# A change to a kernel

A Trainium2 kernel in raw Bass. Each change is traced through the code before it is run; then its result is given, and at the end why.

## The inputs

From the reference program:

~~~python
D_MODEL = 1024
BATCH = 1
SEQ = 256
DEPTH = 2
CHUNK = 64
LOOKBACK_CHUNKS = 8
BAND = (LOOKBACK_CHUNKS + 1) * CHUNK
N_MIXERS = 2
N_HEADS = 16
HEAD_DIM = D_MODEL // N_HEADS
MAX_REL = 128
N_REL = 2 * MAX_REL + 1
SSM_GROUP = 16
SSM_GROUPS = D_MODEL // SSM_GROUP
SSM_STATE = 64
DT_MIN = 1e-3
DT_MAX = 1e-1
N_EXPERT_GROUPS = 4
EXPERTS_PER_GROUP = 8
N_EXPERTS = N_EXPERT_GROUPS * EXPERTS_PER_GROUP
TOP_K = 2
D_EXPERT = D_MODEL // 4
RMS_EPS = 1e-6
NEG_BIG = -1e30
kernel_name = "interleaved_chunkattn_s5_hiermoe"
_drawn_inputs = setup_inputs
def setup_inputs(seed: int = 0) -> dict:
    key = jax.random.key(seed)
    ks = jax.random.split(key, 24)
    n_attn = (DEPTH + 1) // 2
    n_ssm = DEPTH // 2
    D, F = D_MODEL, D_EXPERT
    nrm = jax.random.normal
    f32 = jnp.float32
    log_step = jax.random.uniform(ks[5], (n_ssm, SSM_GROUPS), f32,
                                  float(np.log(DT_MIN)), float(np.log(DT_MAX)))
    lam_im_base = jnp.pi * jnp.arange(SSM_STATE, dtype=f32)
    return {
        "x": nrm(ks[0], (BATCH, SEQ, D), f32),
        "norm_mix": 1.0 + 0.02 * nrm(ks[1], (DEPTH, D), f32),
        "norm_ffn": 1.0 + 0.02 * nrm(ks[2], (DEPTH, D), f32),
        "norm_final": 1.0 + 0.02 * nrm(ks[3], (D,), f32),
        "attn_w_qkv": nrm(ks[4], (n_attn, D, 3 * D), f32) * D ** -0.5,
        "attn_w_o": nrm(ks[6], (n_attn, D, D), f32) * D ** -0.5,
        "attn_rel_bias": 0.1 * nrm(ks[7], (n_attn, N_HEADS, N_REL), f32),
        "ssm_lambda_re": -0.5 + 0.01 * nrm(ks[8], (n_ssm, SSM_GROUPS, SSM_STATE), f32),
        "ssm_lambda_im": lam_im_base + 0.01 * nrm(ks[9], (n_ssm, SSM_GROUPS, SSM_STATE), f32),
        "ssm_log_step": log_step,
        "ssm_b_re": nrm(ks[10], (n_ssm, SSM_GROUPS, SSM_STATE, SSM_GROUP), f32) * (2 * SSM_GROUP) ** -0.5,
        "ssm_b_im": nrm(ks[11], (n_ssm, SSM_GROUPS, SSM_STATE, SSM_GROUP), f32) * (2 * SSM_GROUP) ** -0.5,
        "ssm_c_re": nrm(ks[12], (n_ssm, SSM_GROUPS, SSM_GROUP, SSM_STATE), f32) * SSM_STATE ** -0.5,
        "ssm_c_im": nrm(ks[13], (n_ssm, SSM_GROUPS, SSM_GROUP, SSM_STATE), f32) * SSM_STATE ** -0.5,
        "ssm_d": nrm(ks[14], (n_ssm, D), f32),
        "ssm_w_out": nrm(ks[15], (n_ssm, D, 2 * D), f32) * D ** -0.5,
        "moe_w_group_router": nrm(ks[16], (DEPTH, D, N_EXPERT_GROUPS), f32) * D ** -0.5,
        "moe_b_group_router": 0.01 * nrm(ks[17], (DEPTH, N_EXPERT_GROUPS), f32),
        "moe_w_expert_router": nrm(ks[18], (DEPTH, N_EXPERT_GROUPS, D, EXPERTS_PER_GROUP), f32) * D ** -0.5,
        "moe_b_expert_router": 0.01 * nrm(ks[19], (DEPTH, N_EXPERT_GROUPS, EXPERTS_PER_GROUP), f32),
        "moe_w_gate": nrm(ks[20], (DEPTH, N_EXPERTS, D, F), f32) * D ** -0.5,
        "moe_w_up": nrm(ks[21], (DEPTH, N_EXPERTS, D, F), f32) * D ** -0.5,
        "moe_w_down": nrm(ks[22], (DEPTH, N_EXPERTS, F, D), f32) * F ** -0.5,
    }
def setup_inputs(seed=0):
    import zlib
    import numpy as np
    out = dict(_drawn_inputs(seed))
    spreads = {}
    factors = {}
    for name, (base, spread) in spreads.items():
        noise = np.random.default_rng([zlib.crc32(name.encode()), seed]).standard_normal(out[name].shape)
        drawn = base * np.exp(spread * noise) if base else spread * noise
        out[name] = __import__('jax').numpy.asarray(drawn.astype(out[name].dtype))
    for name, factor in factors.items():
        out[name] = (out[name] * factor).astype(out[name].dtype)
    return out
~~~

## The kernel

This version passes the check below. Parts that the changes do not touch are left out, as marked.

~~~python
from contextlib import ExitStack
import numpy as np
import concourse.bass as bass
from concourse import mybir
F32 = mybir.dt.float32
F32R = mybir.dt.float32r
I32 = mybir.dt.int32
ALU = mybir.AluOpType
ACT = mybir.ActivationFunctionType
AX = mybir.AxisListType
P = 128
D = 1024
T = 256
TT = T // P
KT = D // P
H, HD = 16, 64
HP = H // 2
CH = 64
MAXREL = 128
NREL = 2 * MAXREL + 1
G, GC, NS = 64, 16, 64
ST = G * NS // P
NCH = T // CH
EG, EPG = 4, 8
E = EG * EPG
F = D // 4
FT = F // P
CAP = 64
WINDOWS = T // CAP
# ... lines 30 to 37 left out
REV = 2 * T - 1 - P
WCOL = D // RING
HPS = WCOL // P
UNITS = 6
GU = 2 * D * F // P
TURNS = (2, 4)
def trunk_program(nc, a, out):
    ctx = ExitStack()
    with ctx:
        base = (nc.sbuf_base + 63) // 64 * 64
        where = [base]
        def fixed(name, shape, dt=F32):
            n = int(np.prod(shape[1:])) * 4
            t = nc.alloc_sbuf_tensor_at(name, shape, dt, offset=where[0])
            where[0] += (n + 63) // 64 * 64
            return t
        def sem(name):
            return ctx.enter_context(nc.semaphore(name))
        ring = fixed("ring", [P, RING, SLOT])
        x = fixed("x", [P, TT, D])
        normw = fixed("normw", [P, D])
# ... lines 59 to 65 stand in the diff
        ident = fixed("ident", [P, P])
        before = fixed("before", [P, P])
        ones = fixed("ones", [P, P])
        slot_iota = fixed("slot_iota", [P, CAP])
        rev_e = fixed("rev_e", [P, E])
        rev_g = fixed("rev_g", [P, EG])
        small = fixed("small", [P, 12, TT])
        lam = fixed("lam", [ST, 2, P])
        logstep = fixed("logstep", [ST, 2])
        dskip = fixed("dskip", [P, KT])
        rank = fixed("rank", [P, TT, E])
        gates = fixed("gates", [P, TT, E])
        route = fixed("route", [P, 6, TT, E])
        glog = fixed("glog", [P, TT, NR])
        sel = fixed("sel", [P, TT, E])
        count_i = fixed("count_i", [P, 2], I32)
        sc = fixed("sc", [P, 14, ST])
        arena = where[0]
        def at(name, shape, off, dt=F32):
            return nc.alloc_sbuf_tensor_at(name, shape, dt, offset=arena + 4 * off)
        qk = at("qk", [P, 2, 4, T], 0)
        v = at("v", [P, 2, TT, WCOL], 2048)
        oT = at("oT", [P, KT, T], 3072)
# ... lines 89 to 101 left out
        pickT = at("pickT", [P, 2, T], 10752, F32R)
# ... lines 103 to 107 left out
        disc = at("disc", [ST, 12, P], 13856)
        b_blk = at("b_blk", [P, 2, ST, 2 * GC], 8192)
        c_raw = at("c_raw", [P, 2, KT, 2, NS], 8192)
        b_raw = at("b_raw", [P, 2, ST, GC], 12832)
        b_tmp = at("b_tmp", [P, 2, ST, GC], 13856)
        t_tmp = at("t_tmp", [P, ST * CH // 4], 14880)
        cosT = at("cosT", [P, ST, CH], 8192)
        sinT = at("sinT", [P, ST, CH], 12832)
        yT = at("yT", [P, KT, T], 0)
        decayT = at("decayT", [P, ST, CH], 2048)
        zb = at("zb", [P, 2, 2, 4 * T], 4096)
        qb = at("qb", [P, 2, 4 * T], 10240)
        sig = at("sig", [P, 2, WCOL], 14880)
        yb = at("yb", [P, 2, T], 12288)
        assert arena + 4 * 15392 <= nc.sbuf_usable_end, (arena, nc.sbuf_usable_end)
        ps = ctx.enter_context(nc.psum_tensor("ps", [P, 8, 512], F32))
# ... lines 124 to 128 left out
        const_ready, pool_chain = sem("const_ready"), sem("pool_chain")
        dve_chain = sem("dve_chain")
        slot_full = [sem(f"slot_full{s}") for s in range(RING)]
        down_full = [sem(f"down_full{s}") for s in range(RING)]
        slot_free = [sem(f"slot_free{s}") for s in range(RING)]
        ms_ready, rms_ready, xn_ready = sem("ms_ready"), sem("rms_ready"), sem("xn_ready")
        xh_ready, xl_ready = sem("xh_ready"), sem("xl_ready")
        tr_done, tr_evac = sem("tr_done"), sem("tr_evac")
        qkv_done, qkv_evac = sem("qkv_done"), sem("qkv_evac")
        step_ready, step_exp, ang_ready, ang_sin = (sem(n) for n in ("step_ready", "step_exp", "ang_ready", "ang_sin"))
        par_ready, par_turned, c_turned, b_ready, b_turned, par_evac = (
            sem(n) for n in ("par_ready", "par_turned", "c_turned", "b_ready", "b_turned", "par_evac"))
        den_ready, inv_ready, bT_evac = sem("den_ready"), sem("inv_ready"), sem("bT_evac")
        s_done, nmax_ready, exp_done, p_ready, pt_done, pt_evac_a = (
            sem(n) for n in ("s_done", "nmax_ready", "exp_done", "p_ready", "pt_done", "pt_evac_a"))
        o_done, o_evac = sem("o_done"), sem("o_evac")
        proj_done, proj_added = sem("proj_done"), sem("proj_added")
        logit_done, sel_ready, rank_done = (sem(n) for n in ("logit_done", "sel_ready", "rank_done"))
        glog_ready, gexp_done, e2_ready, e2_done = (sem(n) for n in ("glog_ready", "gexp_done", "e2_ready", "e2_done"))
        count_ready = sem("count_ready")
        bu_done, bu_used, q_ready, q_used, y_done, y_used, gelu_in, gelu_done = (
# ... lines 150 to 156 stand in the diff
                self.gath_done = sem(f"gath_done_{tag}")
                self.xg_evac = sem(f"xg_evac_{tag}")
                self.turn_done = sem(f"turn_done_{tag}")
                self.pt_evac = sem(f"pt_evac_{tag}")
                self.gslot_ready = sem(f"gslot_ready_{tag}")
                self.gu_done = sem(f"gu_done_{tag}")
                self.silu_done = sem(f"silu_done_{tag}")
                self.hid_ready = sem(f"hid_ready_{tag}")
                self.hT_done = sem(f"hT_done_{tag}")
                self.hT_evac = sem(f"hT_evac_{tag}")
                self.down_done = sem(f"down_done_{tag}")
                self.yh_done = sem(f"yh_done_{tag}")
                self.yl_done = sem(f"yl_done_{tag}")
                self.comb_done = sem(f"comb_done_{tag}")
                self.x_added = sem(f"x_added_{tag}")
                self.chain = sem(f"chain_{tag}")
                self.full = None
                self.dfull = None
        main = [MoeSems(f"l{i}") for i in range(2)]
        more = [MoeSems(f"more{i}") for i in range(2)]
# ... lines 177 to 193 left out
        def _(sp):
# ... lines 195 to 204 left out
            lo = bass.AP(tensor=rev_dram.tensor, offset=T - P, ap=[[1, P], [REV, H], [1, P]])
# ... lines 206 to 215 left out
            for layer in range(2):
# ... lines 217 to 223 left out
                sp.dma_start(router_b[:, layer, 0:EG],
                              a["moe_b_group_router"][layer].rearrange("(o g) -> o g", o=1).to_broadcast([P, EG]))\
                 .then_inc(small_loaded, 16)
                sp.dma_start(router_b[:, layer, EG:],
                              a["moe_b_expert_router"][layer].rearrange("(o g) e -> o (g e)", o=1).to_broadcast([P, E]))\
# ... lines 229 to 235 left out
            def gate_up(layer, e, s, full):
                for i, w in enumerate((wg, wu)):
                    src = w[:, bass.ds(E * layer + e, 1), :].rearrange("p o n -> p (o n)")
                    sp.dma_start(ring[:, s, i * n_mat:(i + 1) * n_mat], src).then_inc(full[s], 16)
            def down(layer, e, s, full):
                src = wd[:, bass.ds(E * layer + e, 1), :].rearrange("p o n -> p (o n)")
                sp.dma_start(ring[:, s, GU:SLOT], src).then_inc(full[s], 16)
            def experts(layer):
# ... lines 244 to 255 left out
                most = sp.value_load(count_i[0:1, layer:layer + 1], min_val=0, max_val=T)
# ... lines 257 to 288 left out
        def _(pool):
            pc = Chain(pool, pool_chain)
            def load_normw(i):
                pool.wait_ge(xn_ready, 2 * i)
                pool.dma_start(normw[:], norms[i].rearrange("(o d) -> o d", o=1).to_broadcast([P, D]))\
                    .then_inc(normw_loaded, 16)
            G_ = nc.gpsimd
            def discretise():
# ... lines 297 to 304 left out
                stepb = step.unsqueeze(2).to_broadcast([ST, 2, NS])
# ... lines 306 to 313 left out
                pc(G_.tensor_scalar(t1, cyc, MAGIC, None, ALU.add))
                pc(G_.tensor_scalar(cyc, t1, MAGIC, None, ALU.subtract))
                for part in (c1, c2, c3):
                    pc(G_.tensor_scalar(t1, cyc, part, None, ALU.mult))
                    pc(G_.tensor_tensor(ang, ang, t1, ALU.subtract))
# ... lines 319 to 321 left out
                pc(G_.tensor_tensor(t1, d[:, 6, :], t2, ALU.add))
                G_.tensor_scalar(d[:, 7, :], t1, -1.0, float(np.pi / 2), ALU.mult, ALU.add).then_inc(ang_ready, 1)
# ... lines 324 to 329 left out
                pc(G_.tensor_scalar(nre, t1, -1.0, None, ALU.add))
                pc(G_.tensor_tensor(t1, lr, lr, ALU.mult))
                pc(G_.tensor_tensor(t2, li, li, ALU.mult))
                G_.tensor_tensor(den, t1, t2, ALU.add).then_inc(den_ready, 1)
# ... lines 334 to 336 left out
                pc(G_.tensor_tensor(t1, t1, t2, ALU.add))
# ... lines 338 to 340 left out
                pc(G_.tensor_tensor(t1, t1, t2, ALU.subtract))
                G_.tensor_tensor(d[:, 1, :], t1, inv, ALU.mult).then_inc(par_ready, 1)
            def block_inputs():
# ... lines 344 to 346 left out
                fre = par[:, 0, :].unsqueeze(2).to_broadcast([P, ST, GC])
                fim = par[:, 1, :].unsqueeze(2).to_broadcast([P, ST, GC])
                for r, (fa, fb, op) in enumerate(((fre, fim, ALU.subtract), (fim, fre, ALU.add))):
                    pc(G_.tensor_tensor(b_tmp[:, 0], b_raw[:, 0], fa, ALU.mult))
                    pc(G_.tensor_tensor(b_tmp[:, 1], b_raw[:, 1], fb, ALU.mult))
                    for g2 in range(2):
                        part = slice(NS * g2, NS * (g2 + 1))
                        ins = G_.tensor_tensor(b_blk[part, r, :, GC * g2:GC * (g2 + 1)], b_tmp[part, 0], b_tmp[part, 1], op)
# ... lines 355 to 358 left out
            def tables():
# ... lines 360 to 362 left out
                pc(G_.memset(cosT[:, :, 0:1], 1.0))
                pc(G_.memset(sinT[:, :, 0:1], 0.0))
# ... lines 365 to 367 left out
                while m < CH:
                    parts = 2 if 2 * m == CH else 1
                    k = ST // parts
                    for h in range(parts):
                        mine = slice(k * h, k * (h + 1))
                        t = t_tmp[:, 0:k * m].rearrange("p (s m) -> p s m", m=m)
                        wcb = wc[:, mine].unsqueeze(2).to_broadcast([P, k, m])
                        wsb = ws[:, mine].unsqueeze(2).to_broadcast([P, k, m])
                        c0, s0 = cosT[:, mine, 0:m], sinT[:, mine, 0:m]
                        c1, s1 = cosT[:, mine, m:2 * m], sinT[:, mine, m:2 * m]
                        G_.tensor_tensor(c1, c0, wcb, ALU.mult).then_inc(pool_chain, 1)
                        G_.tensor_tensor(s1, s0, wcb, ALU.mult).then_inc(pool_chain, 1)
                        pc.n += 2
                        pc(G_.tensor_tensor(t, s0, wsb, ALU.mult))
                        pc(G_.tensor_tensor(c1, c1, t, ALU.subtract))
                        pc(G_.tensor_tensor(t, c0, wsb, ALU.mult))
                        pc(G_.tensor_tensor(s1, s1, t, ALU.add))
# ... lines 385 to 387 left out
                    pc(G_.tensor_tensor(wc, u1, u2, ALU.subtract))
                    pc(G_.tensor_scalar(ws, u3, 2.0, None, ALU.mult))
                    m *= 2
                G_.tensor_copy(u1, wc).then_inc(tables_ready, 1)
                pool.wait_ge(tables_ready, 1)
# ... lines 393 to 403 left out
            nc.gpsimd.iota(rev_g[:], pattern=[[-1, EG]], base=EG, channel_multiplier=0,
                           allow_small_or_imprecise_dtypes=True).then_inc(const_ready, 1)
            nc.gpsimd.memset(cT[:], 0.0).then_inc(const_ready, 1)
            load_normw(1)
            discretise()
            pool.wait_ge(xn_ready, 2 + 2)
            for r, name in enumerate(("ssm_c_re", "ssm_c_im")):
                for dup in range(2):
                    pool.dma_start(c_raw[:, r, :, dup, :], a[name][0].rearrange("(i g) c p -> (g c) i p", g=P // GC))\
                        .then_inc(craw_loaded, 16)
            for r, name in enumerate(("ssm_b_re", "ssm_b_im")):
                for g2 in range(2):
                    src = a[name][0].rearrange("(s g) p c -> g p s c", g=2)[g2]
                    pool.dma_start(b_raw[NS * g2:NS * (g2 + 1), r], src).then_inc(braw_loaded, 16)
            load_normw(2)
            block_inputs()
            tables()
            for o in range(KT):
                pool.wait_ge(z_ready, o + 1)
                def by_tile(ap):
# ... lines 424 to 434 stand in the diff
        @block.scalar
        def _(act):
            act.dma_start(rb_row[:], a["attn_rel_bias"][0]).then_inc(rb_loaded, 16)
            act.dma_start(normw[:], norms[0].rearrange("(o d) -> o d", o=1).to_broadcast([P, D]))\
               .then_inc(normw0_loaded, 16)
            act.wait_ge(rev_ready, 1)
            act.dma_start(rev_dram, rb_rev[:]).then_inc(rev_stored, 16)
            def norm_root(i):
                act.wait_ge(ms_ready, i + 1)
                nc.scalar.activation(small[:, 2, :], small[:, 1, :], ACT.Sqrt).then_inc(rms_ready, 1)
            def turn_evac(i):
                for g in range(4):
                    act.wait_ge(tr_done, 4 * i + g + 1)
                    nc.scalar.copy(xnT[:, 2 * g:2 * g + 2, :], ps[:, g % 2, :].rearrange("p (k t) -> p k t", k=2))\
                      .then_inc(tr_evac, 1)
            norm_root(0)
            turn_evac(0)
            def evac_qkv(u):
                s, c = divmod(u, UNITS)
                act.wait_ge(qkv_done, u + 1)
                src = ps[:, u % 3, 0:WCOL]
                dst = qk[:, s % 2, c, :] if c < 4 else v[:, s % 2, c - 4, :]
                if c < HPS:
                    dst = dst.rearrange("p (t q) -> p t q", t=TT)
                    src = src.rearrange("p (t q) -> p t q", t=TT)[:, :, ::-1]
                nc.scalar.copy(dst, src).then_inc(qkv_evac, 1)
            def exps(hp):
                act.wait_ge(nmax_ready, hp + 1)
                for h in range(2):
                    for qt in range(2):
                        w = slice(0, P) if qt == 0 else slice(P, 3 * P)
# ... lines 466 to 471 left out
            def evac_o(hp):
                act.wait_ge(o_done, hp + 1)
                nc.scalar.copy(oT[:, hp, :].rearrange("p (t q) -> p t q", t=TT),
                               ps[:, 7, 0:T].rearrange("p (t q) -> p t q", t=TT)[:, :, ::-1]).then_inc(o_evac, 1)
# ... lines 476 to 525 left out
            def layer_moe(layer):
# ... lines 527 to 541 left out
                most = act.value_load(count_i[0:1, layer:layer + 1], min_val=0, max_val=T)
# ... lines 543 to 567 left out
        def _(dve):
            lk = Chain(dve, dve_chain)
            V = nc.vector
            def norm(i):
                ss, ms, rt, r0, t0, t1, rs = (small[:, j, :] for j in (0, 1, 2, 3, 4, 5, 6))
                for tt in range(TT):
                    lk(V.tensor_tensor_reduce(out=xn[:, tt, :], in0=x[:, tt, :], in1=x[:, tt, :], scale=1.0, scalar=0.0,
                                              op0=ALU.mult, op1=ALU.add, accum_out=ss[:, tt:tt + 1]))
                V.tensor_scalar(ms, ss, 1.0 / D, EPS, ALU.mult, ALU.add).then_inc(ms_ready, 1)
# ... lines 577 to 580 left out
                lk(V.tensor_scalar(t0, t1, -0.5, 1.5, ALU.mult, ALU.add))
# ... lines 582 to 592 left out
            V.tensor_copy(rb_rev[:, 0:far], rb_row[:, NREL - 1:NREL].to_broadcast([H, far])).then_inc(rev_ready, 1)
# ... lines 594 to 596 left out
            for col in (P - CH, 3 * P - CH):
                lk(V.memset(bias[P - CH:P, :, col:col + CH], NEG))
            def att_norm(hp):
# ... lines 600 to 602 left out
                for qt, w in ((0, slice(0, P)), (1, slice(P, 3 * P))):
                    n = w.stop - w.start
                    V.tensor_tensor(s_sb[:, b, :, w], s_sb[:, b, :, w],
                                    stat[:, 2, b, :, qt:qt + 1].to_broadcast([P, 2, n]), ALU.mult).then_inc(p_ready, 1)
            def att_max(hp):
# ... lines 608 to 611 left out
                lk(V.scalar_tensor_tensor(out=s_sb[:, b], in0=ps[:, 3:5, 0:3 * P], scalar=HD ** -0.5,
                                          in1=bias[:, 2 * hp:2 * hp + 2, :], op0=ALU.mult, op1=ALU.add))
# ... lines 614 to 621 left out
            for u in range(2 * RING):
                s, tt = divmod(u, 2)
                dve.wait_ge(proj_done, u + 1)
                xs = x[:, tt, s * WCOL:(s + 1) * WCOL]
                V.tensor_tensor(xs, xs, ps[:, u % 2, 0:WCOL], ALU.add).then_inc(proj_added, 1)
# ... lines 627 to 629 left out
            def routing(layer):
                def bc(ap, n):
                    return ap.unsqueeze(2).to_broadcast([P, TT, n])
# ... lines 633 to 637 left out
                lk(V.tensor_tensor(glog[:], ps[:, 2, 0:TT * NR].rearrange("p (t n) -> p t n", t=TT),
                                   router_b[:, layer].unsqueeze(1).to_broadcast([P, TT, NR]), ALU.add))
                lk(V.tensor_reduce(v0.unsqueeze(2), gl, AX.X, ALU.max))
                V.tensor_tensor(r1[:, :, 0:EG], gl, bc(v0, EG), ALU.subtract).then_inc(glog_ready, 1)
                lk(V.tensor_tensor(r2[:, :, 0:EG], gl, bc(v0, EG), ALU.is_equal))
                lk(V.tensor_tensor(r3[:, :, 0:EG], r2[:, :, 0:EG], rev_g[:].unsqueeze(1).to_broadcast([P, TT, EG]), ALU.mult))
                lk(V.tensor_reduce(v1.unsqueeze(2), r3[:, :, 0:EG], AX.X, ALU.max))
                lk(V.tensor_tensor(r2[:, :, 0:EG], rev_g[:].unsqueeze(1).to_broadcast([P, TT, EG]), bc(v1, EG), ALU.is_equal))
                dve.wait_ge(gexp_done, layer + 1)
                lk(V.tensor_reduce(v1.unsqueeze(2), r0[:, :, 0:EG], AX.X, ALU.add))
                lk(V.reciprocal(v3, v1))
                lk(V.tensor_scalar(r3[:, :, 0:EG], r2[:, :, 0:EG], 1.0, -NEG, ALU.subtract, ALU.mult))
                for tt in range(TT):
                    hot = r2[:, tt, 0:EG].unsqueeze(2).to_broadcast([P, EG, EPG])
                    low = r3[:, tt, 0:EG].unsqueeze(2).to_broadcast([P, EG, EPG])
                    e4 = r4[:, tt, :].rearrange("p (g e) -> p g e", g=EG)
                    lk(V.tensor_tensor(e4, el[:, tt, :].rearrange("p (g e) -> p g e", g=EG), hot, ALU.mult))
                    lk(V.tensor_tensor(e4, e4, low, ALU.add))
                reve = rev_e[:].unsqueeze(1).to_broadcast([P, TT, E])
                def first_max(src, top, hot):
                    lk(V.tensor_reduce(top.unsqueeze(2), src, AX.X, ALU.max))
                    lk(V.tensor_tensor(r3, src, bc(top, E), ALU.is_equal))
                    lk(V.tensor_tensor(r1, r3, reve, ALU.mult))
                    lk(V.tensor_reduce(v0.unsqueeze(2), r1, AX.X, ALU.max))
                    lk(V.tensor_tensor(hot, reve, bc(v0, E), ALU.is_equal))
                first_max(r4, m1, r5)
                lk(V.scalar_tensor_tensor(out=r0, in0=r5, scalar=2.0 * NEG, in1=r4, op0=ALU.mult, op1=ALU.add))
                first_max(r0, v2, r2)
                V.tensor_tensor(v1, v2, m1, ALU.subtract).then_inc(e2_ready, 1)
                V.tensor_tensor(sel[:], r5, r2, ALU.add).then_inc(sel_ready, 1)
                dve.wait_ge(e2_done, layer + 1)
                lk(V.tensor_scalar(v0, v2, 1.0, None, ALU.add))
# ... lines 670 to 674 left out
                lk(V.tensor_tensor(gates[:], r0, r1, ALU.add))
                dve.wait_ge(rank_done, layer + 1)
                lk(V.tensor_scalar(r0, ps[:, 3, 0:TT * E].rearrange("p (t e) -> p t e", t=TT), 1.0, None, ALU.add))
                lk(V.tensor_tensor(r1, r0, sel[:], ALU.mult))
                lk(V.tensor_scalar(rank[:], r1, -1.0, None, ALU.add))
# ... lines 680 to 682 left out
            def make_pick(S, n, it):
                V.tensor_copy(gq[:], gates[:, :, bass.ds(QUAD * it, QUAD)]).then_inc(S.pick_ready, 1)
                for tt in range(TT):
                    rk = rank[:, tt, bass.ds(QUAD * it, QUAD)].unsqueeze(2).to_broadcast([P, QUAD, CAP])
                    V.tensor_tensor(pick[:, tt], slot_iota[:].unsqueeze(1).to_broadcast([P, QUAD, CAP]), rk,
                                    ALU.is_equal).then_inc(S.pick_ready, 1)
            def take_gslot(S, n):
                dve.wait_ge(S.turn_done, n + 1)
                for h in range(2):
                    part = slice(CAP * h, CAP * (h + 1))
                    V.tensor_copy(gslot[part, :], ps[part, 4, 256 + h:256 + h + 7:6]).then_inc(S.gslot_ready, 1)
# ... lines 694 to 698 left out
            def moe_dve(S, n, it, last):
# ... lines 700 to 705 left out
                for r in range(2):
                    dve.wait_ge(S.yh_done, 2 * n + r + 1)
                    V.scalar_tensor_tensor(out=yl[:, r, :].rearrange("p (b n) -> p b n", b=2), in0=ps[:, 6:8, :],
                                           scalar=gslot[:, r:r + 1],
                                           in1=yh[:, r, :].bitcast(F32).rearrange("p (b n) -> p b n", b=2),
                                           op0=ALU.mult, op1=ALU.subtract).then_inc(S.yl_done, 1)
                dve.wait_ge(S.yl_done, 2 * n + 2)
                if not last:
                    take_gslot(S, n + 1)
                for u in range(4):
                    tt, h = divmod(u, 2)
                    dve.wait_ge(S.comb_done, 4 * n + u + 1)
                    xs = x[:, tt, 512 * h:512 * (h + 1)]
                    V.tensor_tensor(xs, xs, ps[:, (0, 1, 6, 7)[u], :], ALU.add).then_inc(S.x_added, 1)
                dve.wait_ge(S.x_added, 4 * n + 8)
            def take_constants():
                dve.wait_ge(c_turned, 1)
                for r in range(2):
                    for half in range(2):
                        for g2 in range(2):
                            part = slice(NS * g2, NS * (g2 + 1))
                            src = ps[part, 2 * r + half, :].rearrange("p (s g c) -> p s g c", g=2, c=GC)[:, :, g2, :]
# ... lines 728 to 737 stand in the diff
                i = 2 * layer + 1
                norm(i)
                for tt in range(TT):
                    dve.wait_ge(xh_ready, 2 * layer + tt + 1)
                    V.tensor_tensor(xl[:, tt, :], xn[:, tt, :], xh[:, tt, :].bitcast(F32), ALU.subtract).then_inc(xl_ready, 1)
                routing(layer)
                S = main[layer]
                moe_start(S, 0, 0)
                if layer == 0:
                    with dve.Fori(0, TURNS[0]) as it:
                        moe_dve(S, it, it, False)
                    take_constants()
                    with dve.Fori(TURNS[0], TURNS[1]) as it:
                        moe_dve(S, it, it, False)
                    dve.wait_ge(b_turned, 1)
                    V.tensor_copy(bT[:], ps[:, 0:4, :].rearrange("p (r h) (i q) -> p r (h i) q", r=2, q=P))\
                     .then_inc(bT_evac, 1)
                    with dve.Fori(TURNS[1], NQ - 1) as it:
                        moe_dve(S, it, it, False)
                else:
# ... lines 758 to 760 left out
                most = dve.value_load(count_i[0:1, layer:layer + 1], min_val=0, max_val=T)
                with dve.If(most > CAP):
                    dve.sem_inc(more[layer].x_added, 4)
                    with dve.Fori(0, WINDOWS - 1) as w:
                        V.tensor_scalar(rank[:], rank[:], float(CAP), None, ALU.subtract)\
                         .then_inc(more[layer].window, 1)
                        dve.wait_ge(more[layer].window, w + 1)
                        moe_start(more[layer], w * NQ, 0, w)
                        with dve.Fori(0, NQ - 1) as it:
                            moe_dve(more[layer], w * NQ + it, it, False)
                        moe_dve(more[layer], w * NQ + NQ - 1, NQ - 1, True)
                dve.nop()
            layer_moe(0)
            norm(2)
            dec_s = par[:, 2, :]
            wc, ws, u1, u2 = (sc[:, j, :] for j in range(4))
            lk(V.tensor_copy(decayT[:], dec_s.unsqueeze(2).to_broadcast([P, ST, CH])))
            lk(V.memset(decayT[:, :, 0:1], 0.0))
            dve.wait_ge(tables_ready, 1)
            wre, wsg = sc[:, 6, :], sc[:, 7:9, :]
            lk(V.tensor_tensor(wre, wc, dec_s, ALU.mult))
# ... lines 782 to 804 stand in the diff
                z = zb[:, o % 2].rearrange("p r (k j t) -> p r k j t", k=NCH, t=CH)
                n = 4 * CH
                for k in range(NCH):
                    for r, part in enumerate((zr, zi)):
                        part = part[:, n * k:n * (k + 1)]
                        ins = V.tensor_tensor_scan(part, dq, part, 0.0, ALU.mult, ALU.add)
                        ins.then_inc(z_ready if (k == NCH - 1 and r) else dve_chain, 1)
                        if not (k == NCH - 1 and r):
                            lk.n += 1
                    if k < NCH - 1:
                        dve.wait_ge(dve_chain, lk.n)
                        last, swapped, head = z[:, :, k, :, CH - 1], z[:, ::-1, k, :, CH - 1], z[:, :, k + 1, :, 0]
                        c1, c2 = sc[:, 10:12, 0:4], sc[:, 12:14, 0:4]
                        V.tensor_tensor(c1, last, wre[:, mine].unsqueeze(1).to_broadcast([P, 2, 4]), ALU.mult)
                        lk(V.tensor_tensor(c2, swapped, wsg[:, :, mine], ALU.mult))
                        lk(V.tensor_tensor(c1, c1, c2, ALU.add))
                        lk(V.tensor_tensor(head, head, c1, ALU.add))
            def finish(o):
                dve.wait_ge(y_done, o + 1)
                if o >= 2:
                    dve.wait_ge(gelu_done, o - 1)
                V.scalar_tensor_tensor(out=yb[:, o % 2, :], in0=xnT[:, o, :], scalar=dskip[:, o:o + 1],
                                       in1=ps[:, 4 + o % 2, 0:T], op0=ALU.mult, op1=ALU.add).then_inc(gelu_in, 1)
            def glu(u):
                s, tt = divmod(u, TT)
                dve.wait_ge(sig_done, u + 1)
                xs = x[:, tt, s * WCOL:(s + 1) * WCOL]
                lk(V.tensor_tensor(sig[:, u % 2, :], sig[:, u % 2, :], ps[:, 6 + u % 2, 0:WCOL], ALU.mult))
# ... lines 833 to 838 stand in the diff
                glu(u)
            dve.wait_ge(glu_added, 2 * RING)
            layer_moe(1)
            norm(4)
        @block.tensor
        def _(pe):
            mm = nc.tensor.matmul
            def turn(i):
                pe.wait_ge(xn_ready, 2 * i + 2)
                for g in range(4):
                    if g >= 2:
                        pe.wait_ge(tr_evac, 4 * i + g - 1)
                    for k in range(2):
                        for tt in range(TT):
                            kt = 2 * g + k
                            ins = nc.tensor.transpose(ps[:, g % 2, (2 * k + tt) * P:(2 * k + tt + 1) * P],
                                                      xn[:, tt, kt * P:(kt + 1) * P], ident[:])
                    ins.then_inc(tr_done, 1)
                pe.wait_ge(tr_evac, 4 * i + 4)
            pe.wait_ge(const_ready, 7)
            turn(0)
            def qkv(u):
                s, c = divmod(u, UNITS)
# ... lines 862 to 866 left out
                for kt in range(KT):
                    if c < 4:
                        ins = mm(ps[:, u % 3, 0:T], w[:, c // HPS, kt, (c % HPS) * P:(c % HPS + 1) * P], xnT[:, kt, :],
                                 start=(kt == 0), stop=(kt == KT - 1))
                    else:
                        ins = mm(ps[:, u % 3, 0:WCOL], xnT[:, kt, (c - 4) * P:(c - 3) * P], w[:, 2, kt, :],
# ... lines 873 to 877 left out
            def scores(hp):
# ... lines 879 to 883 left out
                for h in range(2):
                    rows = slice(HD * h, HD * (h + 1))
                    par_s, pair = (hp // HPS) % 2, hp % HPS
                    q, kk = qk[rows, par_s, pair, :], qk[rows, par_s, HPS + pair, :]
                    mm(ps[:, 3 + h, 0:P], q[:, 0:P], kk[:, 0:P], start=True, stop=True)
                    ins = mm(ps[:, 3 + h, P:3 * P], q[:, P:T], kk[:, 0:T], start=True, stop=True)
# ... lines 890 to 899 left out
            def mix(hp):
# ... lines 901 to 903 left out
                for h in range(2):
                    rows = slice(HD * h, HD * (h + 1))
                    vv = v[:, (hp // HPS) % 2]
                    cols = slice(HD * (2 * (hp % HPS) + h), HD * (2 * (hp % HPS) + h + 1))
                    mm(ps[rows, 7, 0:P], vv[:, 0, cols], pT[:, h, 0:P], start=True, stop=True)
                    mm(ps[rows, 7, P:T], vv[:, 0, cols], pT[:, h, P:2 * P], start=True, stop=False)
                    ins = mm(ps[rows, 7, P:T], vv[:, 1, cols], pT[:, h, 2 * P:3 * P], start=False, stop=True)
# ... lines 911 to 921 left out
            for u in range(2 * RING):
                s, tt = divmod(u, 2)
# ... lines 924 to 927 left out
                for kt in range(KT):
                    ins = mm(ps[:, u % 2, 0:WCOL], oT[:, kt, tt * P:(tt + 1) * P], w[:, kt, :],
# ... lines 930 to 934 left out
            def router(layer):
                pe.wait_ge(small_loaded, 16 * 18)
                for tt in range(TT):
                    for kt in range(KT):
                        ins = mm(ps[:, 2, tt * NR:(tt + 1) * NR], xnT[:, kt, tt * P:(tt + 1) * P],
# ... lines 940 to 942 left out
                mm(ps[:, 3, 0:E], before[:], sel[:, 0, :], start=True, stop=True)
                mm(ps[:, 3, E:2 * E], before[:], sel[:, 1, :], start=True, stop=False)
                mm(ps[:, 3, E:2 * E], ones[:], sel[:, 0, :], start=False, stop=True)
                mm(ps[:, 3, 2 * E:3 * E], ones[:], sel[:, 0, :], start=True, stop=False)
                mm(ps[:, 3, 2 * E:3 * E], ones[:], sel[:, 1, :], start=False, stop=True).then_inc(rank_done, 1)
            def gather(S, n, us):
                xs = [t[:].rearrange("p t (q c) -> p t q c", c=KT) for t in (xh, xl)]
                for u in us:
                    if u >= 2:
                        pe.wait_ge(S.xg_evac, 4 * n + u - 1)
                    for c in range(2):
                        for i in range(2 * TT):
                            part, tt = divmod(i, TT)
                            ins = mm(ps[:, u % 2, c * QS:(c + 1) * QS], xs[part][:, tt, :, 2 * u + c],
                                     pick[:, tt].rearrange("p e s -> p (e s)"), start=(i == 0), stop=(i == 2 * TT - 1))
                    ins.then_inc(S.gath_done, 1)
            def turn_pick(S, n):
# ... lines 960 to 963 left out
                for r in range(2):
                    for tt in range(TT):
                        ins = mm(ps[:, 4, 256 + QUAD * r:256 + QUAD * (r + 1)],
# ... lines 967 to 974 left out
            def moe_pe(S, n, start, dstart, per, dper, last):
                pe.wait_ge(S.xg_evac, 4 * n + 4)
                pe.wait_ge(S.gslot_ready, 2 * n + 2)
                for r in range(2):
                    for h in range(2):
                        pe.wait_ge(S.full[2 * r + h], start + per * (n + 1))
                    for c in range(KT):
                        for h in range(2):
                            s = 2 * r + h
                            w = ring[:, s, 0:GU].rearrange("p (u c f) -> p u c f", u=2, c=KT)[:, :, c, :]
                            ins = mm(ps[CAP * h:CAP * (h + 1), 2 + r, :], xg[:, c, CAP * s:CAP * (s + 1)], w,
# ... lines 986 to 992 left out
                def down_product(r):
# ... lines 994 to 998 left out
                    for j in range(FT):
                        for b in range(2):
                            for h in range(2):
                                s = 2 * r + h
                                w = ring[:, s, GU:SLOT].rearrange("p (j d) -> p j d", j=FT)[:, j, 512 * b:512 * (b + 1)]
                                ins = mm(ps[CAP * h:CAP * (h + 1), 6 + b, :], hidT[:, r, j, CAP * h:CAP * (h + 1)], w,
                                         start=(j == 0), stop=(j == FT - 1))
                    ins.then_inc(S.down_done, 1)
                def combine(us, parts):
                    for u in us:
                        tt, b = divmod(u, 2)
                        for i in parts:
                            r, y = i // 2, (yh, yl)[i % 2]
                            ins = mm(ps[:, (0, 1, 6, 7)[u], :], pickT[:, r, tt * P:(tt + 1) * P],
# ... lines 1013 to 1039 left out
            def turn_constants():
# ... lines 1041 to 1048 left out
                for j, src in enumerate((4, 1, 2, 9, 8)):
                    ins = nc.tensor.transpose(ps[:, 6, j * ST:(j + 1) * ST], disc[:, src, :], ident[0:ST, 0:ST])
# ... lines 1051 to 1061 left out
            def layer_moe(layer):
# ... lines 1063 to 1074 left out
                    turn_inputs()
                    with pe.Fori(TURNS[1], NQ - 1) as it:
                        one_pass(it, False)
                else:
                    with pe.Fori(0, NQ - 1) as it:
                        one_pass(it, False)
                one_pass(NQ - 1, True)
                pe.wait_ge(count_ready, layer + 1)
                most = pe.value_load(count_i[0:1, layer:layer + 1], min_val=0, max_val=T)
                with pe.If(most > CAP):
                    pe.sem_inc(more[layer].ring_passed, 1)
                    def one_more(n, last):
                        moe_pe(more[layer], n, 0, 0, 192, 192, last)
                        pe.wait_ge(more[layer].down_done, 2 * n + 2)
                        pe.sem_inc(more[layer].ring_passed, 1)
                    with pe.Fori(0, WINDOWS - 1) as w:
                        moe_start(more[layer], w * NQ)
                        with pe.Fori(0, NQ - 1) as it:
                            one_more(w * NQ + it, False)
                        one_more(w * NQ + NQ - 1, True)
# ... lines 1095 to 1122 stand in the diff
                if kts[0] == 0:
                    pe.wait_ge(slot_full[s], full_before(1))
                    if u >= 2:
                        pe.wait_ge(glu_added, u - 1)
                w = ring[:, s, 0:KT * 2 * WCOL].rearrange("p (k n) -> p k n", k=KT)
                for kt in kts:
                    ins = mm(ps[:, 6 + u % 2, :], yT[:, kt, tt * P:(tt + 1) * P], w[:, kt, :],
                             start=(kt == 0), stop=(kt == KT - 1))
                if kts[-1] == KT - 1:
                    ins.then_inc(glu_done, 1)
                    if tt == 1:
# ... lines 1134 to 1147 stand in the diff
                        unit(u, (o - 3,))
            pe.wait_ge(gelu_done, KT)
            for u in range(2 * RING):
                unit(u, range(KT - 3, KT) if u < 2 else range(KT))
            layer_moe(1)
_INS = ["x", "norm_mix", "norm_ffn", "norm_final", "attn_w_qkv", "attn_w_o", "attn_rel_bias", "ssm_lambda_re",
        "ssm_lambda_im", "ssm_log_step", "ssm_b_re", "ssm_b_im", "ssm_c_re", "ssm_c_im", "ssm_d", "ssm_w_out",
        "moe_w_group_router", "moe_b_group_router", "moe_w_expert_router", "moe_b_expert_router", "moe_w_gate",
        "moe_w_up", "moe_w_down"]
def kernel(**inputs):
    import concourse.bacc as bacc
    from concourse.bass_utils import run_bass_kernel_spmd
    nc = bacc.Bacc("TRN2", target_bir_lowering=False, num_devices=1)
    arrays, aps = {}, {}
    for name in _INS:
        arr = np.ascontiguousarray(inputs[name])
        arrays[f"in_{name}"] = arr
        aps[name] = nc.dram_tensor(f"in_{name}", arr.shape, mybir.dt.from_np(arr.dtype), kind="ExternalInput").ap()
    out = nc.dram_tensor("out_0", (1, T, D), F32, kind="ExternalOutput").ap()
    trunk_program(nc, aps, out)
    r = run_bass_kernel_spmd(nc, [arrays], core_ids=[0])
    return r.results[0]["out_0"]
~~~

## The check

Each version is built for the chip and then run in the instruction-level simulator with its race detector on. The run must end, and the outputs must be finite and agree with the reference within bounds. A version can fail by a data race, a semaphore race, a deadlock, NaN or inf, wrong values, a read of memory that it has not written, or a refusal by the build. The simulator fills memory that was never written with NaN and refuses most reads of bytes that still belong to an earlier tile.

## Change 1, to the kernel above

~~~diff
--- before.py
+++ after.py
@@ -59,7 +59,8 @@
         xnT_at = where[0]
         xnT = fixed("xnT", [P, KT, T])
         bT = fixed("bT", [P, 2, KT, P])
-        cT = fixed("cT", [P, 3, ST, 2 * GC])
+        cT = fixed("cT", [P, 2, ST, 2 * GC])
+        q4 = fixed("q4", [P, 4 * T])
         par = fixed("par", [P, 5, ST])
         router_w = fixed("router_w", [P, 2, KT, NR])
         router_b = fixed("router_b", [P, 2, NR])
@@ -150,7 +151,7 @@
             sem(n) for n in ("bu_done", "bu_used", "q_ready", "q_used", "y_done", "y_used", "gelu_in", "gelu_done"))
         glu_done, sig_done, glu_added = sem("glu_done"), sem("sig_done"), sem("glu_added")
         out_stored = sem("out_stored")
-        z_ready, tables_ready = sem("z_ready"), sem("tables_ready")
+        q4_ready, z_ready, tables_ready = sem("q4_ready"), sem("z_ready"), sem("tables_ready")
         class MoeSems:
             def __init__(self, tag):
                 self.pick_ready = sem(f"pick_ready_{tag}")
@@ -424,11 +425,20 @@
                     return ap.rearrange("p (k j t) -> p j k t", k=NCH, t=CH)
                 co, si = (t[:, 4 * o:4 * o + 4, :].unsqueeze(2).to_broadcast([P, 4, NCH, CH]) for t in (cosT, sinT))
                 zr, zi = (by_tile(zb[:, o % 2, r, :]) for r in range(2))
-                for m, (z, w) in enumerate(((zr, co), (zi, si), (zi, co), (zr, si))):
-                    if 4 * o + m >= 2:
-                        pool.wait_ge(q_used, 4 * o + m - 1)
-                    nc.gpsimd.tensor_tensor(by_tile(qb[:, m % 2, :]), z, w, ALU.mult).then_inc(q_ready, 1)
-            pool.wait_ge(bu_used, KT)
+                q0, q1 = qb[:, 0, :], qb[:, 1, :]
+                if o:
+                    pool.wait_ge(q_used, 2 * o - 1)
+                nc.gpsimd.tensor_tensor(by_tile(q0), zr, co, ALU.mult).then_inc(pool_chain, 1)
+                pc.n += 1
+                if o:
+                    pool.wait_ge(q_used, 2 * o)
+                pc(nc.gpsimd.tensor_tensor(by_tile(q1), zi, si, ALU.mult))
+                nc.gpsimd.tensor_tensor(q0, q0, q1, ALU.subtract).then_inc(q_ready, 1)
+                pool.wait_ge(q_ready, 2 * o + 1)
+                pc(nc.gpsimd.tensor_tensor(by_tile(q1), zi, co, ALU.mult))
+                pool.wait_ge(q4_ready, o + 1)
+                nc.gpsimd.tensor_tensor(q1, q1, q4[:], ALU.add).then_inc(q_ready, 1)
+            pool.wait_ge(bu_used, 2 * KT)
             pool.wait_ge(z_ready, KT)
             for i in range(3, 5):
                 load_normw(i)
@@ -728,10 +738,9 @@
                             rows = slice(16 * half, 16 * (half + 1))
                             cols = slice(GC * g2, GC * (g2 + 1))
                             if r == 0:
-                                V.tensor_copy(cT[part, 0, rows, cols], src)
+                                lk(V.tensor_copy(cT[part, 0, rows, cols], src))
+                            else:
                                 lk(V.tensor_scalar(cT[part, 1, rows, cols], src, -1.0, None, ALU.mult))
-                            else:
-                                lk(V.tensor_scalar(cT[part, 2, rows, cols], src, -1.0, None, ALU.mult))
                 dve.wait_ge(par_turned, 1)
                 V.tensor_copy(par[:], ps[:, 6, 0:5 * ST].rearrange("p (j s) -> p j s", j=5)).then_inc(par_evac, 1)
             def layer_moe(layer):
@@ -782,23 +791,34 @@
             lk(V.tensor_tensor(wsg[:, 1, :], ws, dec_s, ALU.mult))
             lk(V.tensor_scalar(wsg[:, 0, :], wsg[:, 1, :], -1.0, None, ALU.mult))
             tmp = normw
+            def by_tile(ap):
+                return ap.rearrange("p (k j t) -> p j k t", k=NCH, t=CH)
+            def fourth(o):
+                if o:
+                    dve.wait_ge(q_ready, 2 * o)
+                si = sinT[:, 4 * o:4 * o + 4, :].unsqueeze(2).to_broadcast([P, 4, NCH, CH])
+                V.tensor_tensor(by_tile(q4[:]), by_tile(zb[:, o % 2, 0, :]), si, ALU.mult).then_inc(q4_ready, 1)
+                dve.wait_ge(q4_ready, o + 1)
             def step(o):
                 mine = slice(4 * o, 4 * o + 4)
                 zr, zi = zb[:, o % 2, 0, :], zb[:, o % 2, 1, :]
-                def by_tile(ap):
-                    return ap.rearrange("p (k j t) -> p j k t", k=NCH, t=CH)
-                dve.wait_ge(bu_done, o + 1)
+                dve.wait_ge(bu_done, 2 * o + 1)
                 if o >= 2:
-                    dve.wait_ge(q_ready, 4 * (o - 1))
-                bre, bim = (ps[:, 0:4, T * r:T * (r + 1)].rearrange("p j (k t) -> p j k t", t=CH) for r in range(2))
+                    dve.wait_ge(q_ready, 2 * (o - 1))
+                bre, bim = (ps[:, 2 * r:2 * r + 2, :].rearrange("p b (j k t) -> p (b j) k t", j=2, t=CH) for r in range(2))
                 co, si = (t[:, mine, :].unsqueeze(2).to_broadcast([P, 4, NCH, CH]) for t in (cosT, sinT))
-                V.tensor_tensor(by_tile(zr), bre, co, ALU.mult)
-                V.tensor_tensor(by_tile(zi), bim, co, ALU.mult)
-                lk(V.tensor_tensor(by_tile(tmp[:]), bim, si, ALU.mult))
+                V.tensor_tensor(by_tile(zr), bre, co, ALU.mult).then_inc(dve_chain, 1)
+                V.tensor_tensor(by_tile(tmp[:]), bre, si, ALU.mult).then_inc(bu_used, 1)
+                lk.n += 1
+                dve.wait_ge(bu_done, 2 * o + 2)
+                lk(V.tensor_tensor(by_tile(zi), bim, co, ALU.mult))
+                dve.wait_ge(bu_used, 2 * o + 1)
+                lk(V.tensor_tensor(zi, zi, tmp[:], ALU.subtract))
+                V.tensor_tensor(by_tile(tmp[:]), bim, si, ALU.mult).then_inc(bu_used, 1)
+                dve.wait_ge(bu_used, 2 * o + 2)
                 lk(V.tensor_tensor(zr, zr, tmp[:], ALU.add))
-                V.tensor_tensor(by_tile(tmp[:]), bre, si, ALU.mult).then_inc(bu_used, 1)
-                dve.wait_ge(bu_used, o + 1)
-                lk(V.tensor_tensor(zi, zi, tmp[:], ALU.subtract))
+                if o:
+                    fourth(o - 1)
                 if o >= 2:
                     finish(o - 2)
                 dq = decayT[:, mine, :].rearrange("p j t -> p (j t)")
@@ -833,6 +853,7 @@
                 V.tensor_tensor(xs, xs, sig[:, u % 2, :], ALU.add).then_inc(glu_added, 1)
             for o in range(KT):
                 step(o)
+            fourth(KT - 1)
             finish(KT - 2)
             finish(KT - 1)
             for u in range(2 * RING):
@@ -1095,28 +1116,26 @@
                 pe.nop()
             layer_moe(0)
             turn(2)
-            def inputs(o, part):
-                if part == 0 and o:
-                    pe.wait_ge(bu_used, o)
-                for i in ((0, 1, 2), (3, 4, 5), (6, 7))[part]:
-                    r, j = divmod(i, 4)
+            def inputs(o, r):
+                if o:
+                    pe.wait_ge(bu_used, 2 * (o - 1) + r + 1)
+                for j in range(4):
                     rows = slice(32 * j, 32 * (j + 1))
-                    ins = mm(ps[:, j, T * r:T * (r + 1)], bT[rows, r, o, :], xnT[rows, o, :],
+                    ins = mm(ps[:, 2 * r + j // 2, T * (j % 2):T * (j % 2 + 1)], bT[rows, r, o, :], xnT[rows, o, :],
                              start=True, stop=True, tile_position=(32 * j, 0))
-                if part == 2:
-                    ins.then_inc(bu_done, 1)
-            def outputs(o, m):
-                pe.wait_ge(q_ready, 4 * o + m + 1)
-                if m == 0 and o >= 2:
+                ins.then_inc(bu_done, 1)
+            def outputs(o, r):
+                pe.wait_ge(q_ready, 2 * o + r + 1)
+                if r == 0 and o >= 2:
                     pe.wait_ge(gelu_in, o - 1)
                 for j in range(4):
                     rows = slice(32 * j, 32 * (j + 1))
-                    ins = mm(ps[rows, 4 + o % 2, 0:T], cT[:, (0, 1, 2, 2)[m], 4 * o + j, :],
-                             qb[:, m % 2, :].rearrange("p (k j t) -> p k j t", k=NCH, t=CH)[:, :, j, :],
-                             start=(m == 0), stop=(m == 3), tile_position=(0, 32 * j))
+                    ins = mm(ps[rows, 4 + o % 2, 0:T], cT[:, r, 4 * o + j, :],
+                             qb[:, r, :].rearrange("p (k j t) -> p k j t", k=NCH, t=CH)[:, :, j, :],
+                             start=(r == 0), stop=(r == 1), tile_position=(0, 32 * j))
                 ins.then_inc(q_used, 1)
-                if m == 3:
-                    pe.wait_ge(q_used, 4 * o + 4)
+                if r:
+                    pe.wait_ge(q_used, 2 * o + 2)
                     pe.sem_inc(y_done, 1)
             def unit(u, kts):
                 s, tt = divmod(u, TT)
@@ -1134,14 +1153,13 @@
                         pe.wait_ge(glu_done, u + 1)
                         pe.sem_inc(slot_free[s], 1)
             for o in range(2):
-                for part in range(3):
-                    inputs(o, part)
+                for r in range(2):
+                    inputs(o, r)
             for o in range(KT):
-                outputs(o, 0)
-                for m in range(1, 4):
-                    outputs(o, m)
+                for r in range(2):
                     if o + 2 < KT:
-                        inputs(o + 2, m - 1)
+                        inputs(o + 2, r)
+                    outputs(o, r)
                 if o >= 3:
                     pe.wait_ge(gelu_done, o - 2)
                     for u in range(2):
~~~

### Trace

1. The diff in order.
- `cT` shrinks from `[P, 3, ST, 2*GC]` to `[P, 2, ...]`; new fixed `q4` `[P, 4*T]`.
- New semaphore `q4_ready`.
- GpSimd loop: three products plus a subtract and an add on `qb`; two `q_ready` steps per o; the tail waits `bu_used` 2*KT.
- `take_constants`: `cT[...,0]` holds the real part, `cT[...,1]` minus the imaginary part.
- VectorE: new `fourth(o)`; `step(o)` reordered; `bu_used` counts twice per o; the `ps` view for `bre`/`bim` changes; `fourth(KT - 1)` after the loop.
- TensorE: `inputs(o, r)` writes bank `2*r + j//2`, half `j % 2`; `outputs(o, r)` has two parts; the order of the two changes.

2. Space. `cT` goes from 3*32*32*4 = 12288 bytes to 8192, and `q4` takes 4*256*4 = 4096. The sum is unchanged, so `arena` does not move.

3. Algebra. Before: cre*zr*co, -cre*zi*si, -cim*zi*co, -cim*zr*si. Now q0 = zr*co - zi*si against cre, and q1 = zi*co + zr*si against -cim. These are equal. In `take_constants` each of the eight trips still makes one `lk`, and both planes of `cT` are zeroed by `memset(cT[:], 0.0)` first. Values close.

4. Is the GpSimd chain ordered? At o=0, q0 and q1 are written, and `pc` waits for both counts, because `pc.n += 1` covers the first. The subtract raises `q_ready` to 1 and the queue waits for it before rewriting q1. It then waits `q4_ready` 1, and the add gives `q_ready` 2. At o=4, q0 waits `q_used` 7, which is `outputs(3,0)`, and q1 waits 8, `outputs(3,1)`. At o=7 the waits are 13 and 14. No overwrite of a buffer still being read.

5. `q4` and `zb`. `fourth(o)` waits `q_ready` 2o, so the add of o-1 has read `q4`. `step(o)` for o>=2 waits `q_ready` 2(o-1), so GpSimd has finished with the half used at o-2; `fourth(o-2)` ran inside `step(o-1)` and was waited for through `q4_ready`. Both close.

6. Can the queues block each other? GpSimd at o needs `q4_ready` o+1, set in `step(o+1)`, which needs `bu_done` 2o+4, from `inputs(o+1, 1)`. On TensorE that stands before `outputs(o-1, 1)`. `inputs(o+2, 0)` needs `bu_used` 2(o+1)+1 = 2o+3 and `inputs(o+2, 1)` needs 2o+4; both come from `step(o+1)` before its `fourth` and `finish`. `step(o+1)` needs `q_ready` 2o, which rests on `fourth(o-1)` in `step(o)`. At o=0: `inputs(2,0)` waits 3, set in `step(1)`, whose inputs were issued before the loop. At o=5: `inputs(7,0)` waits 13, from `step(6)`. No cycle is seen; the counts end at `bu_used` 16 = 2*KT.

7. DVE against TensorE in PSUM. `bre` now sits in banks 0 and 1, `bim` in 2 and 3. The second reader of `bre` raises `bu_used` to 2o+1, and DVE is FIFO, so the first has also read. `inputs(o+1, 0)` waits exactly that value. The view `p b (j k t) -> p (b j) k t` has b step 512 and j step 256, which merges to four tiles of 256. That crossing closes.

8. TensorE against itself in PSUM. Do the matmuls of one `inputs` call share a bank? The line is `ps[:, 2 * r + j // 2, T * (j % 2):T * (j % 2 + 1)]` with `tile_position=(32 * j, 0)`, K=32 rows from `rows = slice(32 * j, ...)`. For r=0: j=0 is row tile 0 into bank 0 columns 0..255; j=1 is row tile 32 into bank 0 columns 256..511; j=2 is row tile 64 into bank 1; j=3 is row tile 96 into bank 1. For r=1 the pairs share banks 2 and 3. All write all 128 partitions, so the pairs share every quadrant.

The removed line was `ps[:, j, T * r:T * (r + 1)]`: row tile j always wrote bank j, and the two writes of a bank came from the same row tile. The new map breaks that one-bank-per-row-tile property.

The Trainium skill, in its PSUM page, says that different row tiles may not access one bank at the same time, that software must order them, and that doing so raises a collision error. Its TensorE page says matmuls in different row groups run concurrently, starting about 4 ns apart; disjoint columns do not help, since the guard is bank by quadrant. Between j=0 and j=1 there is no wait: only the last `ins` carries `.then_inc(bu_done, 1)`. This happens at the first call, `inputs(0, 0)`, and at each of the 16 calls.

9. `outputs`. Four matmuls write `ps[rows, 4 + o % 2, 0:T]` at column tiles `(0, 32*j)`, on disjoint quadrants; the same skill page allows column tiles in one bank. Closes.

10. The last `fourth`. In `step(7)` the scan of zr at k=3 raises `dve_chain`, the scan of zi raises `z_ready`, and the step ends without a wait on either. `fourth(7)` then waits `q_ready` 14 only, which rests on GpSimd's trip 6 and not on those scans. It reads `zb[:, 1, 0, :]`, written by the zr scan two instructions earlier on the same engine. For o<7 the next `step`'s `lk` calls wait past that `dve_chain` count, so only the last trip is open. The Trainium skill's VectorE page says the drain does not make a same-engine read after write safe, though one intervening op removed the stale read in its measurement. The order is left without a semaphore.

11. Weighing. Values, space, waits and counts close. Two accesses stay unordered: the row-tile pairs in one PSUM bank, met first at `inputs(0, 0)` and on every call, and the zr scan against `fourth(KT - 1)`. Both belong to the same class, a data race with a PSUM bank conflict included. The forecast is a failure by a race, with the remaining doubt in whether the detector counts these two cases.

Verdict before the run: it fails with a data race (chance of passing: 17 in 100).

### Result

The version failed with a data race.

~~~text
PsumBankConflict: PSUM bank conflict (core 0): PE WRITE(ps) and the earlier PE WRITE(ps) both use PSUM bank 0, partitions 0-31, and nothing orders them: the earlier instruction is PE instruction #1355 and engine PE is only synchronized with PE instructions through #1354. PSUM collision: two Tensor Engine matmuls from different row tiles (stationary operands at SBUF partitions 0 and 32, tiling mode 32x128) write the same PSUM bank quadrant (partitions 0-127 and 0-127) without ordering. The PE array runs different row tiles of one tiling mode concurrently; on trn2 this is NRT error 1004 (PSUM_COLLISION) at 4 or more fp32 columns per matmul and silently wrong sums at 1-2 columns.
Prior Instruction I-4559 :  PE Matmult wait:S[tr_evac]>=12 out=[dt.float32@ps_set:[[4096, 128], [1, 256]]] in=[dt.float32@xnT_52_set:[[2048, 32], [1, 256]], dt.float32@bT_53_set:[[2048, 32], [1, 128]]] start_tensor_calc=True stop_tensor_calc=True tile_size=(32, 128) tile_position=(0, 0) 
Current Instruction I-4560 :  PE Matmult out=[dt.float32@ps_set+256:[[4096, 128], [1, 256]]] in=[dt.float32@xnT_52_set+65536:[[2048, 32], [1, 256]], dt.float32@bT_53_set+65536:[[2048, 32], [1, 128]]] start_tensor_calc=True stop_tensor_calc=True tile_size=(32, 128) tile_position=(32, 0) 
~~~

## Trying a fix

Step 8 found this: PE instruction I-4559 (tile 0, columns 0 to 255) and I-4560 (tile 32, offset 256) both write bank 0. A PE wait must separate each bank's two row tiles. Step 10's zr scan also needs a wait before `fourth(KT - 1)`.

~~~diff
--- before.py
+++ after.py
@@ -803,5 +803,5 @@
                 mine = slice(4 * o, 4 * o + 4)
                 zr, zi = zb[:, o % 2, 0, :], zb[:, o % 2, 1, :]
-                dve.wait_ge(bu_done, 2 * o + 1)
+                dve.wait_ge(bu_done, 4 * o + 2)
                 if o >= 2:
                     dve.wait_ge(q_ready, 2 * (o - 1))
@@ -811,5 +811,5 @@
                 V.tensor_tensor(by_tile(tmp[:]), bre, si, ALU.mult).then_inc(bu_used, 1)
                 lk.n += 1
-                dve.wait_ge(bu_done, 2 * o + 2)
+                dve.wait_ge(bu_done, 4 * o + 4)
                 lk(V.tensor_tensor(by_tile(zi), bim, co, ALU.mult))
                 dve.wait_ge(bu_used, 2 * o + 1)
@@ -854,4 +854,5 @@
             for o in range(KT):
                 step(o)
+            dve.wait_ge(dve_chain, lk.n)
             fourth(KT - 1)
             finish(KT - 2)
@@ -1120,5 +1121,8 @@
                 if o:
                     pe.wait_ge(bu_used, 2 * (o - 1) + r + 1)
-                for j in range(4):
+                for j in (0, 2, 1, 3):
+                    if j == 1:
+                        ins.then_inc(bu_done, 1)
+                        pe.wait_ge(bu_done, 4 * o + 2 * r + 1)
                     rows = slice(32 * j, 32 * (j + 1))
                     ins = mm(ps[:, 2 * r + j // 2, T * (j % 2):T * (j % 2 + 1)], bT[rows, r, o, :], xnT[rows, o, :],
~~~

Tiles 0 and 2 go to different banks; their count is waited for before tiles 1 and 3 reuse those banks. Each call now adds two to `bu_done`, so VectorE waits for 4o + 2 and 4o + 4, reaching 32. The last scan is counted before `fourth(KT - 1)`. No storage or semaphore is added. The main risks are a missed `bu_done` use or another race that the first error hid; neither is visible in the printed paths. Chance of passing: 88 in 100.

The patched version passed the check.

The passing run confirms that the patched version is free of the reported conflict; it was not run on a chip. The wait on `bu_done` cures the fault, and the change's two-part flow stays. It gives up the overlap of row tiles 32 and 96 with tiles 0 and 64 in each call. The wait before `fourth(KT - 1)` was not tested alone, so its need is not proven.

## Why change 1 failed

The deciding rule is in the message and in the Trainium skill's PSUM page: different row tiles of one tiling mode may not access one bank and quadrant at once, and software must order them; disjoint columns do not help. Before the change, `ps[:, j, T * r:T * (r + 1)]` protected these lines, with one bank per row tile.

A chip would be harmed too: at 256 columns the skill page gives error 1004. That was not run.

The trace in hindsight. The forecast was right, by the real cause. Step 8 decided it.

Steps 4 and 10 rest on the `Chain` helper, whose body is not printed, for what `pc` and `lk` wait on.

The result settles that the detector counts the row-tile pairs. It does not settle step 10: the run stopped in `inputs(0, 0)`, before `fourth(KT - 1)`, so whether the zr scan would be flagged there was not shown. The patched version adds `dve.wait_ge(dve_chain, lk.n)` before that call, and no run went without that wait and got so far.

To carry over. When a change remaps the PSUM outputs of matmuls that use different row tiles of one tiling mode, list bank and quadrant for each row tile and check that no two unordered row tiles share one, whatever their columns.
